# A change to a kernel

A Trainium2 kernel in raw Bass. Each change is traced through the code before it is run; then its result is given, and at the end why.

## The inputs

From the reference program:

~~~python
D_MODEL = 1024
BATCH = 1
SEQ = 1024
DEPTH = 1
MEM_LEN = 256
D_MIX = D_MODEL
GLA_WIDTH = D_MIX // 2
GLA_HEADS = 4
GLA_DV = GLA_WIDTH // GLA_HEADS
GLA_DK = GLA_DV // 2
GLA_KEY_WIDTH = GLA_HEADS * GLA_DK
GATE_RANK = 16
GATE_TAU = 16.0
CHUNK = 64
CONV_WIDTH = D_MIX - GLA_WIDTH
CONV_KERNEL = 31
IN_SIZES = (GLA_KEY_WIDTH, GLA_KEY_WIDTH, GLA_WIDTH, GLA_WIDTH, GATE_RANK, GATE_RANK, 2 * CONV_WIDTH)
IN_WIDTH = sum(IN_SIZES)
XATTN_HEADS = 4
XATTN_DH = D_MODEL // XATTN_HEADS
N_EXPERTS = 32
TOP_K = 4
D_FF_EXPERT = D_MODEL
SWIGLU_ALPHA = 1.702
SWIGLU_LIMIT = 7.0
MOE_BLOCK = 128
RMS_EPS = 1e-6
LN_EPS = 1e-5
kernel_name = "hybrid_gla_conformer_moe_encoder"
_drawn_inputs = setup_inputs
def setup_inputs(seed: int = 0) -> dict:
    key = jax.random.key(seed)
    ks = jax.random.split(key, 32)
    f32 = jnp.float32
    nrm = lambda k, shape, s: jax.random.normal(k, shape, f32) * s
    L = DEPTH
    return {
        "x": nrm(ks[0], (BATCH, SEQ, D_MODEL), 1.0),
        "mem": nrm(ks[1], (BATCH, MEM_LEN, D_MODEL), 1.0),
        "norm_mix_g": 1.0 + nrm(ks[2], (L, D_MODEL), 0.02),
        "w_in": nrm(ks[3], (L, D_MODEL, IN_WIDTH), D_MODEL ** -0.5),
        "gate_w2_fwd": nrm(ks[4], (L, GATE_RANK, GLA_KEY_WIDTH), GATE_RANK ** -0.5),
        "gate_b_fwd": nrm(ks[5], (L, GLA_KEY_WIDTH), 0.1),
        "gate_w2_bwd": nrm(ks[6], (L, GATE_RANK, GLA_KEY_WIDTH), GATE_RANK ** -0.5),
        "gate_b_bwd": nrm(ks[7], (L, GLA_KEY_WIDTH), 0.1),
        "gla_norm_g": 1.0 + nrm(ks[8], (L, GLA_DV), 0.02),
        "conv_w": nrm(ks[9], (L, CONV_KERNEL, CONV_WIDTH), CONV_KERNEL ** -0.5),
        "conv_b": nrm(ks[10], (L, CONV_WIDTH), 0.02),
        "conv_ln_g": 1.0 + nrm(ks[11], (L, CONV_WIDTH), 0.02),
        "conv_ln_b": nrm(ks[12], (L, CONV_WIDTH), 0.02),
        "w_out": nrm(ks[13], (L, D_MIX, D_MODEL), D_MIX ** -0.5),
        "norm_xattn_g": 1.0 + nrm(ks[14], (L, D_MODEL), 0.02),
        "norm_mem_g": 1.0 + nrm(ks[15], (L, D_MODEL), 0.02),
        "xattn_wq": nrm(ks[16], (L, D_MODEL, D_MODEL), D_MODEL ** -0.5),
        "xattn_wk": nrm(ks[17], (L, D_MODEL, D_MODEL), D_MODEL ** -0.5),
        "xattn_wv": nrm(ks[18], (L, D_MODEL, D_MODEL), D_MODEL ** -0.5),
        "xattn_wo": nrm(ks[19], (L, D_MODEL, D_MODEL), D_MODEL ** -0.5),
        "norm_ffn_g": 1.0 + nrm(ks[20], (L, D_MODEL), 0.02),
        "router_w": nrm(ks[21], (L, D_MODEL, N_EXPERTS), D_MODEL ** -0.5),
        "router_b": nrm(ks[22], (L, N_EXPERTS), 0.01),
        "exp_w_up": nrm(ks[23], (L, N_EXPERTS, D_MODEL, 2 * D_FF_EXPERT), D_MODEL ** -0.5),
        "exp_b_up": nrm(ks[24], (L, N_EXPERTS, 2 * D_FF_EXPERT), 0.02),
        "exp_w_down": nrm(ks[25], (L, N_EXPERTS, D_FF_EXPERT, D_MODEL), D_FF_EXPERT ** -0.5),
        "exp_b_down": nrm(ks[26], (L, N_EXPERTS, D_MODEL), 0.02),
        "final_norm_g": 1.0 + nrm(ks[27], (D_MODEL,), 0.02),
    }
def setup_inputs(seed=0):
    import zlib
    import numpy as np
    out = dict(_drawn_inputs(seed))
    spreads = {}
    factors = {'norm_xattn_g': 4.807,
     'norm_mem_g': 3.534,
     'exp_b_up': 5.799,
     'exp_b_down': 17.812,
     'final_norm_g': 9.719,
     'norm_ffn_g': 3.727,
     'router_b': 6.42}
    for name, (base, spread) in spreads.items():
        noise = np.random.default_rng([zlib.crc32(name.encode()), seed]).standard_normal(out[name].shape)
        drawn = base * np.exp(spread * noise) if base else spread * noise
        out[name] = __import__('jax').numpy.asarray(drawn.astype(out[name].dtype))
    for name, factor in factors.items():
        out[name] = (out[name] * factor).astype(out[name].dtype)
    return out
~~~

## The kernel

This version passes the check below. Parts that the changes do not touch are left out, as marked.

~~~python
from contextlib import ExitStack
import concourse.bass as bass
from concourse import mybir
F = mybir.dt.float32
FR = mybir.dt.float32r
BF = mybir.dt.bfloat16
I32 = mybir.dt.int32
U32 = mybir.dt.uint32
U8 = mybir.dt.uint8
ALU = mybir.AluOpType
ACT = mybir.ActivationFunctionType
X = mybir.AxisListType.X
P = 128
S = 1024
D = 1024
KT = D // P
TT = S // P
MT = 2
GH, GDV, GDK = 4, 128, 64
GK = GH * GDK
GW = GH * GDV
CW_ = 512
CT = CW_ // P
TAPS = 31
PAD = TAPS // 2
RANK = 16
TAU = 16.0
XH = 4
XDH = D // XH
# ... lines 30 to 38 left out
TAIL = P // 2
# ... lines 40 to 45 left out
LEVELS = [64, 32, 16, 8, 4, 2, 1]
KIB = 1024
BASE = 16512
def build(nc, A):
    with ExitStack() as ctx:
        def sb(name, shape, dt, kib):
            return nc.alloc_sbuf_tensor_at(name, shape, dt, offset=BASE + int(kib * KIB))
        def sem(name):
            return ctx.enter_context(nc.semaphore(name))
        arena = ctx.enter_context(nc.sbuf_tensor("arena", [P, 212800], U8))
        assert arena is not None
        PS = ctx.enter_context(nc.psum_tensor("PS", [P, 8, 512], F))
        NR = 4
        ring = sb("ring", [P, NR, KT, 256], F, 0)
        xH = sb("xH", [P, KT, S], FR, 32)
        xL = [sb("xL0", [P, 6, S], FR, 149), sb("xL1", [P, 2, S], FR, 181)]
        wiH = [sb(f"wiH{i}", [P, KT, 256], FR, 16 + 8 * i) for i in range(2)]
        wiL = sb("wiL", [P, 2, KT, 256], FR, 0)
        gmb = sb("gmb", [P, D], F, 141)
        o_gla = sb("o_gla", [P, TT, GW], F, 32)
# ... lines 66 to 72 stand in the diff
        kT = sb("kT", [P, 2, S], F, 72)
        v_tm = sb("v_tm", [P, TT, GW], F, 80)
        r_tm = sb("r_tm", [P, TT, GW], F, 96)
        UW = S + 2 * PAD
        u_pad = sb("u_pad", [P, CT, UW], F, 112)
        qxT = sb("qxT", [P, KT, S], F, 149)
        mT = sb("mT", [P, KT, MT * P], F, 173)
        sig = sb("sig", [P, S], F, 129)
        sig_glu = [sig, sb("sig1", [P, S], F, 96)]
        yT = sb("yT", [P, CT, S], F, 133)
# ... lines 83 to 90 stand in the diff
        yL = sb("yL", [P, CT, S], FR, 133)
        wuH = [sb(f"wuH{i}", [P, KT, 256], FR, 120 - 24 * i) for i in range(2)]
# ... lines 93 to 102 left out
        ringL = sb("ringL", [P, NR, KT, 256], FR, 0)
        oxH = sb("oxH", [P, KT, S], FR, 32)
        oxL = sb("oxL", [P, KT, S], FR, 149)
        woH = [sb(f"woH{i}", [P, KT, 256], FR, 96 + 16 * i) for i in range(2)]
        woL = [sb(f"woL{i}", [P, KT, 256], FR, 104 + 16 * i) for i in range(2)]
# ... lines 108 to 114 stand in the diff
        ngb = sb("ngb", [P, GDV], F, 202.25)
# ... lines 116 to 123 stand in the diff
        iot = sb("iot", [P, P], F, 206)
        h3T = sb("h3T", [P, 2, KT, P], F, 96)
# ... lines 126 to 194 left out
        s_const = sem("constants_built")
        s_mask = sem("masks_built")
# ... lines 197 to 203 left out
            norms[n] = {k: sem(f"norm_{n}_{k}") for k in
                        ("stats_by_scalar", "stats_by_vector", "scaled", "turned") + ("drained",) * (n != "z")}
# ... lines 206 to 212 stand in the diff
        s_z, s_zabs, s_zln, s_zmin, s_la, s_scan, s_tot, s_rb, s_dec = (
            sem(n) for n in ("gate_product", "gate_abs", "gate_softplus", "gate_min", "log_decay", "scanned",
                             "totals", "suffix_ready", "window_decay"))
        s_sub, s_ex, s_kq, s_gram, s_sel = (
            sem(n) for n in ("exponent_ready", "decay_ready", "decayed_kq", "gram_product", "scores_selected"))
        s_ket, s_kev, s_U, s_st, s_st0, s_op, s_oe = (
# ... lines 219 to 223 left out
        s_dhi, s_dlp, s_dlv, s_wil = (sem(n) for n in ("dense_hi", "dense_lo_by_pool", "dense_lo_by_vector", "w_in_lo"))
        s_yh, s_yl, s_al = (sem(n) for n in ("y_hi", "y_lo", "a_lo"))
        s_sr, s_osq = sem("r_sigmoid"), sem("o_squares")
# ... lines 227 to 234 left out
        s_gx, s_rk, s_rg, s_oh, s_tm, s_gdt, s_gde, s_bd, s_bdr = (
            sem(n) for n in ("gate_exp", "rank_product", "r_gated", "row_onehot", "token_map_product",
                             "gates_turned", "gates_turned_out", "bias_down_product", "bias_down_added"))
# ... lines 238 to 265 left out
        N_IN, g_out = 11, 19
        SPLIT_BEFORE_TAP = ({7: 5, 15: 6, 23: 7}, {0: 8, 8: 9, 16: 10})
        slot_of = [g % 2 if g < N_IN else g % NR for g in range(len(chunks))]
# ... lines 269 to 272 left out
        def normalised(n):
            h, t = n // TT, n % TT
# ... lines 275 to 280 stand in the diff
            return PS[:, n % 8, 0:width]
# ... lines 282 to 293 left out
        def _(sp):
            sp.dma_start(mem_tm[:], mem_in).then_inc(norms["m"]["loaded"], 16)
            for i in range(4):
                sp.dma_start(xres[:, 2 * i:2 * i + 2, :], x_in[:, 2 * i:2 * i + 2, :]).then_inc(s_xld[i], 16)
            for g, (w, c0) in enumerate(chunks):
                if 2 <= g < N_IN + NR:
                    last = used[min(g, N_IN + 1) - 2]
# ... lines 301 to 306 stand in the diff
                    sp.wait_ge(s_const, 1)
                    fresh_rows = acc_dram[S:S + 2 * P, :].rearrange("(p b) (r c) -> p (b r) c", p=P, c=P)
                    sp.dma_start(fresh_rows, ones[:].unsqueeze(1).broadcast_to(
                        [P, fresh_rows.shape[1], P])).then_inc(s_xre, 16)
                    sp.wait_ge(s_oe, 2 * 16)
                    sp.dma_start(xres[:], x_in).then_inc(s_xre, 16)
# ... lines 313 to 360 left out
            sp.wait_ge(s_out, 16 * TT)
        @block.gpsimd
        def _(pool):
            nc.gpsimd.memset(ones[:], 1.0).then_inc(s_const, 1)
            nc.gpsimd.memset(W2[:], 0.0).then_inc(s_w2z, 1)
            pool.wait_ge(s_const, 1)
            nc.gpsimd.affine_select(out=ident[:], in_=ones[:], compare_op=ALU.is_equal, fill=0.0, base=0,
# ... lines 368 to 382 stand in the diff
                nc.gpsimd.tensor_tensor(ringL[:, slot], ring[:, slot], wuH[c % 2][:].bitcast(F), ALU.subtract
# ... lines 384 to 459 left out
        def _(act):
# ... lines 461 to 470 left out
            def norm_stats(n, src, tiles):
                N = norms[n]
# ... lines 473 to 494 left out
            def drain_memory(groups):
                for n in groups:
                    d = drain("mem", n)
                    dst = kx[:, n, :] if n < 8 else vx[:, n % 2, 256 * ((n - 8) // 2):256 * ((n - 8) // 2 + 1)]
                    nc.scalar.copy(dst, PS[:, 4 + n % 4, 0:256]).then_inc(d, 1)
# ... lines 500 to 566 left out
            for c in range(CT):
                act.wait_ge(s_lnv, 12 + c)
                act.wait_ge(s_lnp, 4)
                nc.scalar.activation(o_gla[:, 2 * c:2 * c + 2, :], yT[:, c, :].rearrange("p (a b) -> p a b", a=2),
                                     ACT.Identity, bias=PV[:, LB + c:LB + c + 1],
                                     scale=PV[:, LG_ + c:LG_ + c + 1]).then_inc(s_lna, 1)
            for c in range(CT):
                act.wait_ge(s_lna, 6 + c)
                nc.scalar.activation(yT[:, c, :], yT[:, c, :], ACT.Sigmoid, bias=PV[:, LB + c:LB + c + 1],
                                     scale=PV[:, LG_ + c:LG_ + c + 1]).then_inc(s_lna, 1)
            def split_w_out(c):
                g = g_out + c
                act.wait_ge(s_ring[slot_of[g]], 16 * fills[g])
                if c == 1:
                    act.wait_ge(s_ov, 6)
                if c >= 2:
                    act.wait_ge(s_mm["out"], TT * (c - 1))
# ... lines 584 to 590 stand in the diff
                    nc.scalar.activation(KQ[:, d, 512 * th:512 * (th + 1)], PS[:, n, :], ACT.Abs,
                                         bias=PV[:, ZB + 2 * d + p:ZB + 2 * d + p + 1]).then_inc(s_zabs, 1)
                act.wait_ge(s_zabs, 4 * (p + 1))
# ... lines 594 to 627 stand in the diff
            for b in range(2):
                for c in range(CT):
                    n = 2 * c + b
                    act.wait_ge(s_at, CT * b + c + 1)
                    nc.scalar.copy(aH[:, c, 512 * b:512 * (b + 1)], PS[:, n, :]).then_inc(s_ae, 1)
# ... lines 633 to 856 left out
        @block.vector
# ... lines 858 to 867 stand in the diff
            nc.vector.tensor_copy(PV[:, 0:NPV], PS[:, 6, 0:NPV]).then_inc(s_pvc, 1)
            nc.vector.tensor_copy(CWT[:], PS[:, 7, 0:TAPS * CT]).then_inc(s_pvc, 1)
            dve.wait_ge(s_pvc, 2)
            def norm_scale(n, src, tiles, g, dst):
                N = norms[n]
# ... lines 873 to 878 left out
                def evac(t):
                    for b in range(2):
                        dve.wait_ge(N["turned"], 2 * t + b + 1)
                        bank = 2 * (t % 4) + b
# ... lines 883 to 895 left out
            def split_norm(n, gain, gains, low_part):
                N = norms[n]
# ... lines 898 to 913 left out
            def x_lo(t):
                cols = slice(P * t, P * (t + 1))
                for b in range(2):
                    dve.wait_ge(s_xh, 2 * t + b + 1)
                    pieces = ((0, 4),) if b == 0 else ((4, 6), (6, 8))
                    for k0, k1 in pieces:
                        dst = xL[0][:, k0:k1, cols] if k0 < 6 else xL[1][:, :, cols]
# ... lines 921 to 930 left out
            def glu_tile(c):
                dve.wait_ge(s_dr["in"], 2 + 8 * (c // 2) + 4 + 2 * (c % 2 + 1))
                uc = u_pad[:, c, PAD:PAD + S]
                nc.vector.tensor_tensor(uc, uc, sig_glu[c % 2][:], ALU.mult).then_inc(s_u, 1)
            for c in range(4):
                w_in_lo(c)
# ... lines 937 to 943 stand in the diff
                for j in range(TAPS):
# ... lines 945 to 978 left out
            for c in range(CT):
                dve.wait_ge(s_lna, 10 + c)
                nc.vector.tensor_tensor(yT[:, c, :].rearrange("p (a b) -> p a b", a=2),
                                        yT[:, c, :].rearrange("p (a b) -> p a b", a=2),
                                        o_gla[:, 2 * c:2 * c + 2, :], ALU.mult).then_inc(s_lnv, 1)
            rg = r_tm[:].rearrange("p w (h c) -> p (w h) c", h=GH)
            def y_lo(i):
                dve.wait_ge(s_yh, 2 - i)
                two = slice(2 * i, 2 * i + 2)
# ... lines 988 to 996 stand in the diff
                    dve.wait_ge(s_zabs, 4 * p + n + 1)
                    nc.vector.tensor_scalar(EX[:, d, 512 * th:512 * (th + 1)], PS[:, n, :],
# ... lines 999 to 1015 stand in the diff
                nc.vector.tensor_copy(TTd[:, 0, 1, :], ends(Rb[:])).then_inc(s_tot, 1)
# ... lines 1017 to 1080 stand in the diff
                    dve.wait_ge(s_U, 14 * p + n + 1)
                    if n >= 2:
                        dve.wait_ge(s_st, 14 * p + n - 1)
# ... lines 1084 to 1104 stand in the diff
            nc.vector.tensor_scalar(st8[:, 1, :], st8[:, 0, :], 1.0 / GDV, RMS_EPS, ALU.mult, ALU.add
                                    ).then_inc(s_ov, 1)
            dve.wait_ge(s_oa, 1)
            nc.vector.reciprocal(st8[:, 3, :], st8[:, 2, :]).then_inc(s_ov, 1)
            dve.wait_ge(s_ov, 2)
            dve.wait_ge(s_rg, 2)
            half = TT * GH // 2
# ... lines 1112 to 1188 left out
            N = norms["z"]
# ... lines 1190 to 1471 left out
        def _(pe):
# ... lines 1473 to 1477 left out
            def norm_turn(n, tiles):
                N = norms[n]
# ... lines 1480 to 1510 left out
            def chunk_rows():
                nonlocal g, n
                pe.wait_ge(s_wil, g + 1)
                for t in range(TT):
                    split_group(n, bank_groups(n, 256), True, slice(0, 256), slice(P * t, P * (t + 1)))
                    n += 1
# ... lines 1517 to 1526 stand in the diff
                    for k in range(KT):
                        w = ring[:, slot_of[g], k, :]
                        if c < 4:
                            lhs, rhs = w[:, P * i:P * (i + 1)], mT[:, k, :]
                        else:
# ... lines 1532 to 1538 stand in the diff
                chunk_T()
            for c in range(4):
                chunk_rows()
            pe.wait_ge(s_dr["in"], 58)
            pe.wait_ge(s_cv, TAPS * CT)
# ... lines 1544 to 1548 left out
            pe.wait_ge(s_lna, CT)
            for th in range(2):
                for c in range(CT):
                    ins = pe.matmul(PS[:, 2 + th, :], ones[:], o_gla[:, 2 * c + th, :],
# ... lines 1553 to 1602 stand in the diff
                        pe.wait_ge(s_st, 14 * p + i - 3)
# ... lines 1604 to 1622 stand in the diff
                for c in range(CT):
                    for i in range(4):
                        ins = pe.transpose(PS[:, 2 * c + b, P * i:P * (i + 1)],
                                           o_gla[:, 4 * b + i, P * c:P * (c + 1)], ident[:])
# ... lines 1627 to 1898 left out
~~~

## The check

Each version is built for the chip and then run in the instruction-level simulator with its race detector on. The run must end, and the outputs must be finite and agree with the reference within bounds. A version can fail by a data race, a semaphore race, a deadlock, NaN or inf, wrong values, a read of memory that it has not written, or a refusal by the build. The simulator fills memory that was never written with NaN and refuses most reads of bytes that still belong to an earlier tile.

## Change 1, to the kernel above

~~~diff
--- before.py
+++ after.py
@@ -66,7 +66,8 @@
         EX = sb("EX", [P, 2, S], F, 48)
         KQ = sb("KQ", [P, 2, S], F, 56)
         KQ2 = sb("KQ2", [P, 2, S], F, 120)
-        KEt = sb("KEt", [P, 4, 512], F, 48)
+        KEt = sb("KEt", [P, 4, 512], F, 173)
+        KQf1 = sb("KQf1", [P, 2, S], F, 0)
         SR = sb("SR", [P, TT, GW], F, 157)
         xres = sb("xres", [P, TT, D], F, 64)
         qT = sb("qT", [P, 2, S], F, 64)
@@ -83,8 +84,9 @@
         mem_tm = sb("mem_tm", [P, MT, D], F, 133)
         Bf = sb("Bf", [P, S], F, 149)
         Rb = sb("Rb", [P, S], F, 153)
-        Ssc = sb("Ssc", [P, 2, TT, P], F, 157)
-        ST = sb("ST", [P, 2, TT, P], F, 165)
+        Ssc = [sb("Ssc0", [P, 2, TT, P], F, 157), sb("Ssc1", [P, 2, TT, P], F, 16)]
+        Dsc = sb("Dsc", [P, 2, TT, 32], F, 193)
+        ST = [sb("ST0", [P, 2, TT, P], F, 165), sb("ST1", [P, 2, TT, P], F, 8)]
         aH = sb("aH", [P, CT, S], FR, 149)
         aL = sb("aL", [P, CT, S], FR, 48)
         yH = [sb(f"yH{i}", [P, 2, S], FR, 165 + 24 * i) for i in range(2)]
@@ -108,7 +110,7 @@
         ident = sb("ident", [P, P], F, 197)
         ones = sb("ones", [P, P], F, 197.5)
         before = sb("before", [P, P], F, 198)
-        masks = sb("masks", [P, 7, P], U8, 198.5)
+        masks = sb("masks", [P, 5, 32], U8, 198.5)
         W2 = sb("W2", [2 * RANK, 2, GK], F, 199.5)
         PV = sb("PV", [P, 64], F, 201.5)
         CWT = sb("CWT", [P, TAPS * CT], F, 201.75)
@@ -116,8 +118,8 @@
         st8 = sb("st8", [P, 4, 32], F, 202.75)
         TTd = sb("TTd", [P, 2, 2, TT], F, 203.25)
         smx = sb("smx", [P, 4, 4], F, 203.4375)
-        xor = sb("xor", [P, P], I32, 203.5)
-        mtmp = sb("mtmp", [P, P], F, 204)
+        xor = sb("xor", [P, 32], I32, 203.5)
+        mtmp = sb("mtmp", [P, 32], F, 204)
         PVr = sb("PVr", [64, P], F, 204.5)
         CWr = sb("CWr", [TAPS * CT, P], F, 205)
         pid = sb("pid", [P, 8], F, 205.5)
@@ -206,7 +208,7 @@
         norms["m"]["loaded"] = sem("memory_loaded")
         s_mm = {k: sem(f"{k}_product") for k in ("mem", "in", "out", "q", "o")}
         s_dr = {k: sem(f"{k}_drained") for k in ("mem", "in", "out", "q", "o")}
-        s_pad = sem("margins_zeroed")
+        s_plc = sem("scores_placed")
         s_u = sem("glu_ready")
         s_cv = sem("conv_tap")
         s_lnp, s_lna, s_lnv = sem("ln_by_tensor"), sem("ln_by_scalar"), sem("ln_by_vector")
@@ -275,6 +277,25 @@
             return 4 * TT * h + min(4 * t + 6, 4 * TT)
         def score_bank(n):
             return PS[:, n % 3, 0:256]
+        DIAG = (0, 3, 4, 5, 6, 7)
+        def exps_of(p, step):
+            base = {"ends": (14, 18), "starts": (16, 20)}
+            return base[step][p] if step in base else (0, 22)[p] + 2 * step
+        def differences_of(p, step):
+            return (14, 16)[p] if step == "ends" else (0, 18)[p] + 2 * step
+        def products_of(p, step):
+            base = {"ends": (8, 10), "starts": (9, 11)}
+            return base[step][p] if step in base else (0, 11)[p] + step + 1
+        def decayed_q(p):
+            return (kT[:, 0, :], qT[:, 0, :]) if p == 0 else (KQf1[:, 0, :], KQf1[:, 1, :])
+        def value_banks(p, w):
+            return 4 + 2 * (w % 2) if p == 0 else 2 * (w % 4)
+        STEPS_AFTER = {3: (0, 4), 4: (4, 8), 5: (8, 12), 6: (12, 14)}
+        def gram_banks(L):
+            return 2 * (L % 2)
+        def diag_scores(L, rows=slice(0, P)):
+            b = gram_banks(L)
+            return PS[rows, b:b + 2, 0:256].rearrange("p h (w c) -> p h w c", w=TT)
         GM, ZB, CB, LG_, LB = 0, 8, 12, 16, 20
         NPV = 24
         def bank_groups(n, width=512):
@@ -301,6 +322,8 @@
                     sp.wait_ge(s_mm[last[0]], last[1])
                 elif g >= NR:
                     sp.wait_ge(s_mm[used[g - NR][0]], used[g - NR][1])
+                if g == g_out + 1:
+                    sp.wait_ge(s_op, 32)
                 sp.dma_start(ring[:, slot_of[g]], w[:, c0:c0 + 256].rearrange("(k p) n -> p k n", p=P)
                              ).then_inc(s_ring[slot_of[g]], 16)
                 if g == 18 + NR:
@@ -368,15 +391,15 @@
                                     pattern=[[-1, P]], channel_multiplier=1).then_inc(s_const, 1)
             nc.gpsimd.affine_select(out=before[:], in_=ones[:], compare_op=ALU.is_gt, fill=0.0, base=0,
                                     pattern=[[1, P]], channel_multiplier=-1).then_inc(s_const, 1)
-            nc.gpsimd.iota(xor[:], pattern=[[1, P]], base=0, channel_multiplier=0).then_inc(s_const, 1)
-            nc.gpsimd.iota(mtmp[:].bitcast(I32), pattern=[[0, P]], base=0, channel_multiplier=1).then_inc(s_const, 1)
+            nc.gpsimd.iota(xor[:], pattern=[[1, 32]], base=0, channel_multiplier=0).then_inc(s_const, 1)
+            nc.gpsimd.iota(mtmp[:].bitcast(I32), pattern=[[0, 32]], base=0, channel_multiplier=1).then_inc(s_const, 1)
             nc.gpsimd.iota(pid[:], pattern=[[P, 8]], base=1, channel_multiplier=1,
                            allow_small_or_imprecise_dtypes=True).then_inc(s_const, 1)
             nc.gpsimd.iota(iot[:], pattern=[[1, P]], base=0, channel_multiplier=0,
                            allow_small_or_imprecise_dtypes=True).then_inc(s_const, 1)
             for c in range(CT):
-                nc.gpsimd.memset(u_pad[:, c, 0:PAD], 0.0).then_inc(s_pad, 1)
-                nc.gpsimd.memset(u_pad[:, c, PAD + S:UW], 0.0).then_inc(s_pad, 1)
+                nc.gpsimd.memset(u_pad[:, c, 0:PAD], 0.0).then_inc(s_const, 1)
+                nc.gpsimd.memset(u_pad[:, c, PAD + S:UW], 0.0).then_inc(s_const, 1)
             def w_out_lo(c):
                 pool.wait_ge(s_dhi, N_IN + c + 1)
                 slot = slot_of[g_out + c]
@@ -584,7 +607,9 @@
                 nc.scalar.copy(wuH[c % 2][:], ring[:, slot_of[g]]).then_inc(s_dhi, 1)
             def split_y(i):
                 nc.scalar.copy(yH[i][:], yT[:, 2 * i:2 * i + 2, :]).then_inc(s_yh, 1)
-            for p in range(2):
+            def softplus(p):
+                if p:
+                    act.wait_ge(s_gram, 16)
                 for n in range(4):
                     d, th = n // 2, n % 2
                     act.wait_ge(s_z, 4 * p + n + 1)
@@ -594,34 +619,94 @@
                 nc.scalar.activation(KQ[:], KQ[:], ACT.Exp, scale=-1.0).then_inc(s_zln, 1)
                 act.wait_ge(s_zln, 2 * p + 1)
                 nc.scalar.activation(KQ[:], KQ[:], ACT.Ln, bias=1.0).then_inc(s_zln, 1)
-                drain_memory(range(8 * p, 8 * p + 4))
-                if p == 0:
-                    nc.scalar.activation(SR[:], r_tm[:], ACT.Sigmoid).then_inc(s_sr, 1)
+            def window_decays(p):
                 act.wait_ge(s_tot, 2 * (p + 1))
                 nc.scalar.activation(TTd[:, 1], TTd[:, 0], ACT.Exp, scale=1.0 / TAU).then_inc(s_dec, 1)
-                for l in range(8):
-                    act.wait_ge(s_sub, 8 * p + l + 1)
-                    nc.scalar.activation(EX[:], EX[:], ACT.Exp, scale=1.0 / TAU).then_inc(s_ex, 1)
-                    if l == 0:
-                        drain_memory(range(8 * p + 4, 8 * p + 8))
-                    if l == 7:
-                        for b in range(4):
-                            act.wait_ge(s_ket, 4 * p + b + 1)
-                            nc.scalar.copy(KEt[:, b, :], PS[:, b, :]).then_inc(s_kev, 1)
-                act.wait_ge(s_U, 14 * (p + 1))
-                nc.scalar.activation(EX[:, 0, :], Bf[:], ACT.Exp, scale=1.0 / TAU)
+            def exps(p, step):
+                for i in range(2):
+                    act.wait_ge(s_sub, differences_of(p, step) + i + 1)
+                    nc.scalar.activation(EX[:, i, :], EX[:, i, :], ACT.Exp, scale=1.0 / TAU).then_inc(s_ex, 1)
+            def exps_from_starts(p):
+                act.wait_ge(s_kq, products_of(p, "ends"))
+                nc.scalar.activation(EX[:, 0, :], Bf[:], ACT.Exp, scale=1.0 / TAU).then_inc(s_ex, 1)
                 nc.scalar.activation(EX[:, 1, :], Rb[:], ACT.Exp, scale=1.0 / TAU).then_inc(s_ex, 1)
+            def place_halves(p):
+                act.wait_ge(s_gram, 2 * (8 * p + 2))
+                for hh in range(2):
+                    for h in range(2):
+                        rows, cols = slice(64 * h, 64 * (h + 1)), slice(64 * (1 - h), 64 * (2 - h))
+                        ins = nc.scalar.copy(Ssc[p][rows, hh, :, cols], PS[rows, gram_banks(1) + hh, :].rearrange(
+                            "p (w c) -> p w c", w=TT))
+                ins.then_inc(s_plc, 1)
+            def place_quarters(p):
+                act.wait_ge(s_gram, 2 * (8 * p + 3))
+                for q in range(4):
+                    rows, other = slice(32 * q, 32 * (q + 1)), q ^ 1
+                    ins = nc.scalar.copy(Ssc[p][rows, :, :, 32 * other:32 * (other + 1)], diag_scores(2, rows))
+                ins.then_inc(s_plc, 1)
+            def place_diagonal(p):
+                act.wait_ge(s_sel, 6 * (p + 1))
+                for q in range(4):
+                    rows = slice(32 * q, 32 * (q + 1))
+                    ins = nc.scalar.copy(Ssc[p][rows, :, :, rows], Dsc[rows, :, :, :])
+                ins.then_inc(s_plc, 1)
+            def keys_turned(p):
                 if p:
-                    act.wait_ge(s_lnv, 19)
-                    split_y(1)
-                    split_w_out(0)
-                for n in range(16):
-                    act.wait_ge(s_op, 16 * p + n + 1)
-                    w, hh = n // 2, n % 2
-                    h = 2 * p + hh
-                    nc.scalar.activation(sig[:, P * (n % 8):P * (n % 8 + 1)], PS[:, n % 4, 0:P], ACT.Square,
-                                         accum_out=st8[:, 0, GH * w + h:GH * w + h + 1]).then_inc(s_osq, 1)
-                    nc.scalar.copy(o_gla[:, w, GDV * h:GDV * (h + 1)], PS[:, n % 4, 0:P]).then_inc(s_oe, 1)
+                    act.wait_ge(s_U, 14)
+                for b in range(4):
+                    act.wait_ge(s_ket, 4 * p + b + 1)
+                    nc.scalar.copy(KEt[:, b, :], PS[:, 4 + b, :]).then_inc(s_kev, 1)
+            def drain_values(p, windows):
+                for w in windows:
+                    for hh in range(2):
+                        h, bank = 2 * p + hh, value_banks(p, w) + hh
+                        act.wait_ge(s_op, 16 * p + 2 * w + hh + 1)
+                        sq = (2 * w + hh) % 8
+                        nc.scalar.activation(sig[:, P * sq:P * (sq + 1)], PS[:, bank, 0:P], ACT.Square,
+                                             accum_out=st8[:, 0, GH * w + h:GH * w + h + 1]).then_inc(s_osq, 1)
+                        nc.scalar.copy(o_gla[:, w, GDV * h:GDV * (h + 1)], PS[:, bank, 0:P]).then_inc(s_oe, 1)
+            softplus(0)
+            drain_memory(range(4))
+            nc.scalar.activation(SR[:], r_tm[:], ACT.Sigmoid).then_inc(s_sr, 1)
+            drain_memory(range(4, 8))
+            window_decays(0)
+            for l in range(7):
+                exps(0, l)
+                if l == 2:
+                    place_halves(0)
+                if l == 3:
+                    place_quarters(0)
+                if l >= 3:
+                    drain_memory((5 + l,))
+            exps(0, "ends")
+            drain_memory((12,))
+            place_diagonal(0)
+            drain_memory((13,))
+            exps_from_starts(0)
+            drain_memory((14, 15))
+            keys_turned(0)
+            softplus(1)
+            window_decays(1)
+            exps(1, "ends")
+            exps_from_starts(1)
+            drain_values(0, range(4))
+            exps(1, 0)
+            exps(1, 1)
+            drain_values(0, (4, 5))
+            exps(1, 2)
+            place_halves(1)
+            drain_values(0, (6, 7))
+            exps(1, 3)
+            place_quarters(1)
+            keys_turned(1)
+            for l in range(4, 7):
+                exps(1, l)
+            place_diagonal(1)
+            act.wait_ge(s_lnv, 19)
+            act.wait_ge(s_plc, 6)
+            split_y(1)
+            split_w_out(0)
+            drain_values(1, range(TT))
             act.wait_ge(s_ov, 1)
             nc.scalar.activation(st8[:, 2, :], st8[:, 1, :], ACT.Sqrt).then_inc(s_oa, 1)
             split_y(0)
@@ -858,10 +943,12 @@
         def _(dve):
             dve.wait_ge(s_const, 5)
             nc.vector.tensor_tensor(xor[:], xor[:], mtmp[:].bitcast(I32), ALU.bitwise_xor).then_inc(s_mask, 1)
-            for l, s in enumerate(LEVELS):
-                dve.wait_ge(s_mask, 2 * l + 1)
+            dve.wait_ge(s_mask, 1)
+            nc.vector.tensor_scalar(xor[:], xor[:], 31, None, ALU.bitwise_and).then_inc(s_mask, 1)
+            for l, s in enumerate(LEVELS[2:]):
+                dve.wait_ge(s_mask, 2 * l + 2)
                 nc.vector.tensor_scalar(mtmp[:], xor[:], float(2 * s), None, ALU.is_lt).then_inc(s_mask, 1)
-                dve.wait_ge(s_mask, 2 * l + 2)
+                dve.wait_ge(s_mask, 2 * l + 3)
                 nc.vector.scalar_tensor_tensor(out=masks[:, l, :], in0=xor[:], scalar=float(s), in1=mtmp[:],
                                                op0=ALU.is_ge, op1=ALU.mult).then_inc(s_mask, 1)
             dve.wait_ge(s_pvt, 2)
@@ -937,7 +1024,7 @@
             glu_tile(0)
             glu_tile(1)
             w_in_lo(4)
-            dve.wait_ge(s_pad, 2 * CT)
+            dve.wait_ge(s_const, 7 + 2 * CT)
             cv = 0
             for c2 in range(2):
                 dve.wait_ge(s_u, 2 * c2 + 2)
@@ -988,9 +1075,10 @@
                 nc.vector.tensor_tensor(yL[:, two, :], yT[:, two, :], yH[i][:].bitcast(F), ALU.subtract
                                         ).then_inc(s_yl, 1)
             dve.wait_ge(s_par, 10 * 16)
-            for p in range(2):
-                if p:
-                    dve.wait_ge(s_kq, 9 * p)
+            wins = lambda ap: ap.rearrange("p (w c) -> p w c", w=TT)
+            ends = lambda ap: wins(ap)[:, :, P - 1:P].rearrange("p w c -> p (w c)")
+            tot = lambda d: TTd[:, 0, d, :].unsqueeze(2).broadcast_to([P, TT, P])
+            def gate_minima(p):
                 for n in range(4):
                     d, th = n // 2, n % 2
                     dve.wait_ge(s_z, 4 * p + n + 1)
@@ -999,17 +1087,16 @@
                                             PV[:, ZB + 2 * d + p:ZB + 2 * d + p + 1], 0.0,
                                             ALU.add, ALU.min).then_inc(s_zmin, 1)
                 dve.wait_ge(s_zmin, 4 * (p + 1))
+            def cumulated(p):
                 dve.wait_ge(s_zln, 2 * (p + 1))
                 nc.vector.tensor_tensor(EX[:], EX[:], KQ[:], ALU.subtract).then_inc(s_la, 1)
                 dve.wait_ge(s_la, p + 1)
-                for d, dst in ((0, Bf), (1, Rb)):
+                for d, to in ((0, Bf), (1, Rb)):
                     for w in range(TT):
-                        nc.vector.tensor_tensor_scan(out=dst[:, P * w:P * (w + 1)], data0=ones[:],
+                        nc.vector.tensor_tensor_scan(out=to[:, P * w:P * (w + 1)], data0=ones[:],
                                                      data1=EX[:, d, P * w:P * (w + 1)], initial=0.0,
                                                      op0=ALU.mult, op1=ALU.add).then_inc(s_scan, 1)
                 dve.wait_ge(s_scan, 16 * (p + 1))
-                wins = lambda ap: ap.rearrange("p (w c) -> p w c", w=TT)
-                ends = lambda ap: wins(ap)[:, :, P - 1:P].rearrange("p w c -> p (w c)")
                 if p:
                     dve.wait_ge(s_st, 14 * p)
                 nc.vector.tensor_copy(TTd[:, 0, 0, :], ends(Bf[:])).then_inc(s_tot, 1)
@@ -1017,64 +1104,52 @@
                 dve.wait_ge(s_tot, 2 * (p + 1))
                 nc.vector.tensor_tensor(Rb[:], EX[:, 1, :], Rb[:], ALU.subtract).then_inc(s_rb, 1)
                 dve.wait_ge(s_rb, 2 * p + 1)
-                tot = lambda d: TTd[:, 0, d, :].unsqueeze(2).broadcast_to([P, TT, P])
                 nc.vector.tensor_tensor(wins(Rb[:]), wins(Rb[:]), tot(1), ALU.add).then_inc(s_rb, 1)
                 dve.wait_ge(s_rb, 2 * p + 2)
-                def exponents(l):
-                    s = LEVELS[l]
-                    v3 = lambda ap: ap.rearrange("p (g h c) -> p g h c", h=2, c=s)
-                    bref = v3(Bf[:])[:, :, 0, s - 1:s].broadcast_to([P, S // (2 * s), s])
-                    rref = v3(Rb[:])[:, :, 1, 0:1].broadcast_to([P, S // (2 * s), s])
-                    B_, R_, K_, Q_ = v3(Bf[:]), v3(Rb[:]), v3(EX[:, 0, :]), v3(EX[:, 1, :])
-                    nc.vector.tensor_tensor(K_[:, :, 0, :], bref, B_[:, :, 0, :], ALU.subtract)
-                    nc.vector.tensor_tensor(K_[:, :, 1, :], rref, R_[:, :, 1, :], ALU.subtract)
-                    nc.vector.tensor_tensor(Q_[:, :, 0, :], R_[:, :, 0, :], rref, ALU.subtract)
-                    nc.vector.tensor_tensor(Q_[:, :, 1, :], B_[:, :, 1, :], bref, ALU.subtract).then_inc(s_sub, 1)
-                def select(l):
-                    for b in range(4):
-                        hh, half = b // 2, b % 2
-                        L = 8 * p + l
-                        dve.wait_ge(s_gram, 4 * L + b + 1)
-                        if l and b == 0:
-                            dve.wait_ge(s_sel, 4 * L)
-                        scores = Ssc[:, hh, 4 * half:4 * half + 4, :]
-                        products = PS[:, 4 * (L % 2) + b, :].rearrange("p (w c) -> p w c", w=4)
-                        if l == 0:
-                            ins = nc.vector.tensor_copy(scores, products)
-                        else:
-                            ins = nc.vector.copy_predicated(
-                                scores, masks[:, l - 1:l, :].broadcast_to([P, 4, P]), products)
-                        ins.then_inc(s_sel, 1)
-                exponents(0)
-                if p == 0:
-                    dve.wait_ge(s_sr, 1)
-                    dve.wait_ge(s_dr["in"], 58)
-                    nc.vector.tensor_tensor(r_tm[:], r_tm[:], SR[:], ALU.mult).then_inc(s_rg, 1)
-                dve.wait_ge(s_rg, 1)
-                for l in range(7):
-                    dve.wait_ge(s_ex, 9 * p + l + 1)
-                    if l >= 2:
-                        dve.wait_ge(s_gram, 32 * p + 4 * l)
-                    dst = (KQ, KQ2)[l % 2]
-                    nc.vector.tensor_tensor(dst[:, 0, :], EX[:, 0, :], kT[:, p, :], ALU.mult)
-                    nc.vector.tensor_tensor(dst[:, 1, :], EX[:, 1, :], qT[:, p, :], ALU.mult).then_inc(s_kq, 1)
-                    dve.wait_ge(s_kq, 9 * p + l + 1)
-                    if l < 6:
-                        exponents(l + 1)
-                    else:
-                        nc.vector.tensor_tensor(wins(EX[:, 0, :]), tot(0), wins(Bf[:]), ALU.subtract)
-                        nc.vector.tensor_tensor(wins(EX[:, 1, :]), tot(1), wins(Rb[:]),
-                                                ALU.subtract).then_inc(s_sub, 1)
-                    select(l)
-                dve.wait_ge(s_ex, 9 * p + 8)
-                nc.vector.tensor_tensor(KQ2[:, 0, :], EX[:, 0, :], kT[:, p, :], ALU.mult)
-                nc.vector.tensor_tensor(KQ2[:, 1, :], EX[:, 1, :], kT[:, p, :], ALU.mult).then_inc(s_kq, 1)
-                select(7)
-                nc.vector.memset(ST[:, 0, 0, :], 0.0).then_inc(s_st0, 1)
-                nc.vector.memset(ST[:, 1, TT - 1, :], 0.0).then_inc(s_st0, 1)
+            def exponents(l):
+                s = LEVELS[l]
+                v3 = lambda ap: ap.rearrange("p (g h c) -> p g h c", h=2, c=s)
+                bref = v3(Bf[:])[:, :, 0, s - 1:s].broadcast_to([P, S // (2 * s), s])
+                rref = v3(Rb[:])[:, :, 1, 0:1].broadcast_to([P, S // (2 * s), s])
+                B_, R_, K_, Q_ = v3(Bf[:]), v3(Rb[:]), v3(EX[:, 0, :]), v3(EX[:, 1, :])
+                nc.vector.tensor_tensor(K_[:, :, 0, :], bref, B_[:, :, 0, :], ALU.subtract)
+                nc.vector.tensor_tensor(K_[:, :, 1, :], rref, R_[:, :, 1, :], ALU.subtract).then_inc(s_sub, 1)
+                nc.vector.tensor_tensor(Q_[:, :, 0, :], R_[:, :, 0, :], rref, ALU.subtract)
+                nc.vector.tensor_tensor(Q_[:, :, 1, :], B_[:, :, 1, :], bref, ALU.subtract).then_inc(s_sub, 1)
+            def exponents_to_ends():
+                nc.vector.tensor_tensor(wins(EX[:, 0, :]), tot(0), wins(Bf[:]), ALU.subtract).then_inc(s_sub, 1)
+                nc.vector.tensor_tensor(wins(EX[:, 1, :]), tot(1), wins(Rb[:]), ALU.subtract).then_inc(s_sub, 1)
+            def select(p, l):
+                L = 8 * p + l
+                dve.wait_ge(s_gram, 2 * (L + 1))
+                if l == 0:
+                    if p:
+                        dve.wait_ge(s_plc, 3 * p)
+                    ins = nc.vector.tensor_copy(Dsc[:], diag_scores(L))
+                else:
+                    dve.wait_ge(s_sel, 6 * p + DIAG.index(l))
+                    mask = masks[:, l - 3:l - 2, :].unsqueeze(1).broadcast_to([P, 2, TT, 32])
+                    ins = nc.vector.copy_predicated(Dsc[:], mask, diag_scores(L))
+                ins.then_inc(s_sel, 1)
+            def decayed(p, step, to, k, q):
+                dve.wait_ge(s_ex, exps_of(p, step) + 1)
+                nc.vector.tensor_tensor(to[0], EX[:, 0, :], k, ALU.mult)
+                dve.wait_ge(s_ex, exps_of(p, step) + 2)
+                nc.vector.tensor_tensor(to[1], EX[:, 1, :], q, ALU.mult).then_inc(s_kq, 1)
+                dve.wait_ge(s_kq, products_of(p, step))
+            def keys_to_ends(p):
+                if p:
+                    dve.wait_ge(s_ket, 4)
+                decayed(p, "ends", (KQ2[:, 0, :], KQ2[:, 1, :]), kT[:, p, :], kT[:, p, :])
+            def queries_from_starts(p):
+                decayed(p, "starts", decayed_q(p), qT[:, p, :], qT[:, p, :])
+            def empty_states(p):
+                nc.vector.memset(ST[p][:, 0, 0, :], 0.0).then_inc(s_st0, 1)
+                nc.vector.memset(ST[p][:, 1, TT - 1, :], 0.0).then_inc(s_st0, 1)
                 dve.wait_ge(s_st0, 2 * (p + 1))
                 dve.wait_ge(s_dec, p + 1)
-                for n in range(14):
+            def states(p, first, last):
+                for n in range(first, last):
                     d = n % 2
                     w = n // 2 if d == 0 else TT - 1 - n // 2
                     to = w + 1 if d == 0 else w - 1
@@ -1084,21 +1159,60 @@
                     for hh in range(2):
                         a, b = GDK * hh, GDK * (hh + 1)
                         ins = nc.vector.scalar_tensor_tensor(
-                            out=ST[a:b, d, to, :], in0=ST[a:b, d, w, :], scalar=TTd[a:b, 1, d, w:w + 1],
+                            out=ST[p][a:b, d, to, :], in0=ST[p][a:b, d, w, :], scalar=TTd[a:b, 1, d, w:w + 1],
                             in1=PS[a:b, 4 + n % 4, P * hh:P * (hh + 1)], op0=ALU.mult, op1=ALU.add)
                     ins.then_inc(s_st, 1)
-                dve.wait_ge(s_ex, 9 * p + 9)
-                nc.vector.tensor_tensor(KQ[:, 0, :], EX[:, 0, :], qT[:, p, :], ALU.mult)
-                nc.vector.tensor_tensor(KQ[:, 1, :], EX[:, 1, :], qT[:, p, :], ALU.mult).then_inc(s_kq, 1)
-                if p == 0:
-                    nc.vector.tensor_tensor(rg, rg, ngb[:].unsqueeze(1).broadcast_to([P, TT * GH, GDV]), ALU.mult
-                                            ).then_inc(s_rg, 1)
+            gate_minima(0)
+            cumulated(0)
+            exponents(0)
+            dve.wait_ge(s_sr, 1)
+            dve.wait_ge(s_dr["in"], 58)
+            nc.vector.tensor_tensor(r_tm[:], r_tm[:], SR[:], ALU.mult).then_inc(s_rg, 1)
+            dve.wait_ge(s_rg, 1)
+            for l in range(7):
+                if l >= 2:
+                    dve.wait_ge(s_gram, 2 * l)
+                to = (KQ, KQ2)[l % 2]
+                decayed(0, l, (to[:, 0, :], to[:, 1, :]), kT[:, 0, :], qT[:, 0, :])
+                if l < 6:
+                    exponents(l + 1)
                 else:
-                    y_lo(1)
-                    dve.wait_ge(s_dhi, N_IN + 1)
-                    slot = slot_of[g_out]
-                    nc.vector.tensor_tensor(ringL[:, slot], ring[:, slot], wuH[0][:].bitcast(F), ALU.subtract
-                                            ).then_inc(s_wil, 1)
+                    exponents_to_ends()
+                if l in DIAG:
+                    select(0, l)
+            keys_to_ends(0)
+            select(0, 7)
+            queries_from_starts(0)
+            gate_minima(1)
+            empty_states(0)
+            states(0, 0, 14)
+            nc.vector.tensor_tensor(rg, rg, ngb[:].unsqueeze(1).broadcast_to([P, TT * GH, GDV]), ALU.mult
+                                    ).then_inc(s_rg, 1)
+            cumulated(1)
+            exponents_to_ends()
+            keys_to_ends(1)
+            queries_from_starts(1)
+            exponents(0)
+            empty_states(1)
+            for l in range(7):
+                if l >= 2:
+                    dve.wait_ge(s_gram, 2 * (8 + l))
+                if l == 1:
+                    dve.wait_ge(s_ket, 8)
+                to = (KQ, KQ2)[l % 2]
+                decayed(1, l, (to[:, 0, :], to[:, 1, :]), kT[:, 1, :], qT[:, 1, :])
+                if l < 6:
+                    exponents(l + 1)
+                if l in DIAG:
+                    select(1, l)
+                if l in STEPS_AFTER:
+                    states(1, *STEPS_AFTER[l])
+            select(1, 7)
+            y_lo(1)
+            dve.wait_ge(s_dhi, N_IN + 1)
+            slot = slot_of[g_out]
+            nc.vector.tensor_tensor(ringL[:, slot], ring[:, slot], wuH[0][:].bitcast(F), ALU.subtract
+                                    ).then_inc(s_wil, 1)
             og = o_gla[:].rearrange("p w (h c) -> p (w h) c", h=GH)
             dve.wait_ge(s_oe, 32)
             dve.wait_ge(s_osq, 32)
@@ -1517,10 +1631,10 @@
                 g += 1
             norm_turn("m", MT)
             norm_turn("x", TT)
-            def memory_chunk(c):
+            def memory_chunk(c, halves=(0, 1)):
                 nonlocal g
                 pe.wait_ge(s_ring[slot_of[g]], 16 * fills[g])
-                for i in range(2):
+                for i in halves:
                     m = 2 * c + i
                     if m >= 4:
                         pe.wait_ge(s_dr["mem"], m - 3)
@@ -1532,7 +1646,8 @@
                             lhs, rhs = mT[:, k, P * i:P * (i + 1)], w
                         ins = pe.matmul(PS[:, 4 + m % 4, 0:256], lhs, rhs, start=(k == 0), stop=(k == KT - 1))
                     ins.then_inc(s_mm["mem"], 1)
-                g += 1
+                if halves[-1] == 1:
+                    g += 1
             n = 0
             chunk_T(fts=1)
             for c in range(6):
@@ -1553,50 +1668,52 @@
                                     start=(c == 0), stop=(c == CT - 1))
                 ins.then_inc(s_lnp, 1)
             pe.wait_ge(s_lnv, 10)
-            for p in range(2):
-                if p:
-                    pe.wait_ge(s_oe, 16 * p)
+            def gates(p):
                 for i in range(4):
                     d, th = i // 2, i % 2
                     pe.matmul(PS[:, i, :], W2[:, d, P * p:P * (p + 1)], gT[:, 512 * th:512 * (th + 1)],
                               start=True, stop=True).then_inc(s_z, 1)
-                if p:
-                    pe.wait_ge(s_st, 14 * p)
-                memory_chunk(4 * p)
-                memory_chunk(4 * p + 1)
-                for l in range(8):
-                    L = 8 * p + l
-                    if l == 0:
-                        pe.wait_ge(s_zmin, 4 * (p + 1))
-                        pe.wait_ge(s_zabs, 4 * (p + 1))
-                    else:
-                        pe.wait_ge(s_kq, 9 * p + l)
-                        if l >= 2:
-                            pe.wait_ge(s_sel, 4 * (L - 1))
-                    K_, Q_ = (kT[:, p, :], qT[:, p, :]) if l == 0 else (
-                        (KQ, KQ2)[(l - 1) % 2][:, i, :] for i in range(2))
-                    for b in range(4):
-                        hh, half = b // 2, b % 2
-                        for w in range(4):
-                            a = slice(P * (4 * half + w), P * (4 * half + w + 1))
+            def scores(p, l):
+                L = 8 * p + l
+                if l == 0:
+                    pe.wait_ge(s_zmin, 4 * (p + 1))
+                    pe.wait_ge(s_zabs, 4 * (p + 1))
+                else:
+                    pe.wait_ge(s_kq, products_of(p, l - 1))
+                    if l in (3, 4):
+                        pe.wait_ge(s_plc, 3 * p + l - 2)
+                    elif l >= 2:
+                        pe.wait_ge(s_sel, 6 * p + DIAG.index(l - 2) + 1)
+                K_, Q_ = (kT[:, p, :], qT[:, p, :]) if l == 0 else (
+                    (KQ, KQ2)[(l - 1) % 2][:, i, :] for i in range(2))
+                size = 64 if l == 1 else 32
+                for w in range(TT):
+                    for q in range(P // size):
+                        partner = q ^ 1 if l in (1, 2) else q
+                        for hh in range(2):
                             hp = slice(GDK * hh, GDK * (hh + 1))
-                            ins = pe.matmul(PS[:, 4 * (L % 2) + b, P * w:P * (w + 1)], K_[hp, a], Q_[hp, a],
-                                            start=True, stop=True)
-                        ins.then_inc(s_gram, 1)
-                    if l == 0:
-                        memory_chunk(4 * p + 2)
-                        memory_chunk(4 * p + 3)
-                        pe.wait_ge(s_dr["mem"], 8 * (p + 1))
-                pe.wait_ge(s_kq, 9 * p + 8)
-                pe.wait_ge(s_sel, 32 * (p + 1))
+                            keys = slice(P * w + size * q, P * w + size * (q + 1))
+                            queries = slice(P * w + size * partner, P * w + size * (partner + 1))
+                            ins = pe.matmul(PS[size * q:size * (q + 1), gram_banks(L) + hh, size * w:size * (w + 1)],
+                                            K_[hp, keys], Q_[hp, queries], start=True, stop=True)
+                            if w == TT - 1 and q == P // size - 1:
+                                ins.then_inc(s_gram, 1)
+            def turn_keys(p):
+                pe.wait_ge(s_kq, products_of(p, "ends"))
+                if p == 0:
+                    pe.wait_ge(s_dr["mem"], 16)
+                else:
+                    pe.wait_ge(s_oe, 16)
                 for b in range(4):
                     for i in range(4):
                         m = 4 * b + i
-                        ins = pe.transpose(PS[:, b, P * i:P * (i + 1)],
+                        ins = pe.transpose(PS[:, 4 + b, P * i:P * (i + 1)],
                                            KQ2[:, m // TT, P * (m % TT):P * (m % TT + 1)], ident[:])
                     ins.then_inc(s_ket, 1)
-                pe.wait_ge(s_kev, 4 * (p + 1))
-                for i in range(14):
+            def updates(p, first, last):
+                if first == 0:
+                    pe.wait_ge(s_kev, 4 * (p + 1))
+                for i in range(first, last):
                     d = i % 2
                     w = i // 2 if d == 0 else TT - 1 - i // 2
                     if i >= 4:
@@ -1604,19 +1721,58 @@
                     m = TT * d + w
                     pe.matmul(PS[:, 4 + i % 4, 0:256], KEt[:, m // 4, P * (m % 4):P * (m % 4 + 1)],
                               v_tm[:, w, 256 * p:256 * (p + 1)], start=True, stop=True).then_inc(s_U, 1)
-                pe.wait_ge(s_kq, 9 * p + 9)
-                pe.wait_ge(s_st, 14 * (p + 1))
-                for i in range(16):
-                    w, hh = i // 2, i % 2
-                    h = 2 * p + hh
-                    if i >= 4:
-                        pe.wait_ge(s_oe, 16 * p + i - 3)
-                    o = PS[:, i % 4, 0:P]
-                    hp = slice(GDK * hh, GDK * (hh + 1))
+            def values(p, windows):
+                for w in windows:
+                    if w == 0:
+                        pe.wait_ge(s_kq, products_of(p, "starts"))
+                        pe.wait_ge(s_st, 14 * (p + 1))
+                        pe.wait_ge(s_plc, 3 * (p + 1))
+                    ahead = 2 if p == 0 else 4
+                    if w >= ahead:
+                        pe.wait_ge(s_oe, 16 * p + 2 * (w - ahead) + 2)
                     tw = slice(P * w, P * (w + 1))
-                    pe.matmul(o, Ssc[:, hh, w, :], v_tm[:, w, P * h:P * (h + 1)], start=True, stop=False)
-                    pe.matmul(o, KQ[hp, 0, tw], ST[hp, 0, w, :], start=False, stop=False)
-                    pe.matmul(o, KQ[hp, 1, tw], ST[hp, 1, w, :], start=False, stop=True).then_inc(s_op, 1)
+                    o = [PS[:, value_banks(p, w) + hh, 0:P] for hh in range(2)]
+                    for hh in range(2):
+                        h = 2 * p + hh
+                        pe.matmul(o[hh], Ssc[p][:, hh, w, :], v_tm[:, w, P * h:P * (h + 1)], start=True, stop=False)
+                    for d in range(2):
+                        for hh in range(2):
+                            hp = slice(GDK * hh, GDK * (hh + 1))
+                            ins = pe.matmul(o[hh], decayed_q(p)[d][hp, tw], ST[p][hp, d, w, :], start=False,
+                                            stop=d == 1)
+                            if d == 1:
+                                ins.then_inc(s_op, 1)
+            gates(0)
+            memory_chunk(0)
+            memory_chunk(1)
+            scores(0, 0)
+            memory_chunk(2)
+            memory_chunk(3)
+            for l in range(1, 8):
+                scores(0, l)
+                memory_chunk(4 + (l - 1) // 2, ((l - 1) % 2,))
+            memory_chunk(7, (1,))
+            turn_keys(0)
+            pe.wait_ge(s_sel, 6)
+            gates(1)
+            updates(0, 0, 14)
+            scores(1, 0)
+            values(0, range(4))
+            scores(1, 1)
+            values(0, (4, 5))
+            scores(1, 2)
+            values(0, (6, 7))
+            turn_keys(1)
+            scores(1, 3)
+            updates(1, 0, 4)
+            scores(1, 4)
+            updates(1, 4, 8)
+            scores(1, 5)
+            updates(1, 8, 12)
+            scores(1, 6)
+            updates(1, 12, 14)
+            scores(1, 7)
+            values(1, range(TT))
             pe.wait_ge(s_oe, 32)
             for b in range(2):
                 pe.wait_ge(s_ov, 4 + 2 * b)
~~~

### Trace

1. The diff, hunk by hunk.
- Buffers: `KEt` moves from 48 to 173. `KQf1` goes to 0. `Ssc` and `ST` become pairs (157/16 and 165/8). `Dsc` is new at 193. `masks`, `xor` and `mtmp` shrink to 32 columns.
- Semaphores: `s_pad` goes and `s_plc` comes. The helpers `exps_of`, `differences_of`, `products_of`, `decayed_q`, `value_banks`, `gram_banks` and `diag_scores` are added.
- SP: `wait_ge(s_op, 32)` before the load of g = 20.
- Pool: narrower iotas, and margin memsets that now raise `s_const`.
- ACT: the loop over p becomes functions and an explicit order, with `s_ex` raised twice per step.
- DVE: mask building, `s_const` 15, and the p loop cut into functions. `s_sub` rises twice per step, `s_gram` counts 2 per step and `s_sel` counts 6 per p.
- PE: half-chunk `memory_chunk`, block `scores`, `turn_keys` in banks 4-7, `updates`, `values`, and a new interleaved order.

2. Masks and constants. Pool raises `s_const` for ones, ident, before, xor, mtmp, pid and iot (7), then 8 margins, so 15 = `7 + 2 * CT`. `s_mask` is 1 after the xor and 2 after the AND. Level 0 waits 2 then 3, level 1 waits 4 then 5, and the last waits 10 then 11. `LEVELS[2:]` has 5 entries for 5 mask rows, and `select` uses row `l - 3`. Any consumer of `s_mask` in the left-out parts cannot be seen.

3. Ring overlays. A slot is 8 KiB, so `KQf1`, `ST1` and `Ssc1` occupy slots 0, 1 and 2. Memory chunks are g = 11..18, and the last in those slots are 16, 17 and 18. PE consumes all of them before `gates(1)`, and the writes to all three buffers come after waits that PE meets later than that. Would the `w_out` loads overwrite live data? g = 19 is slot 3, which is untouched. g = 20, 21 and 22 stand behind `sp.wait_ge(s_op, 32)`. Closed by that line.

4. Other overlays. `KEt` at 173 shares bytes with `mT`. Its first write waits `s_ket`, raised after all memory matmuls on PE, whose matmuls complete in program order (the Trainium skill, PSUM page). `Ssc0` shares with `SR`. `place_halves(0)` follows `exps(0, 2)`, whose `s_sub` increment follows `dve.wait_ge(s_rg, 1)`. `Dsc` (193-195) lies under `yH[1]` (189-197), and `split_y(1)` waits `s_plc` 6. `kx` and `vx` are placed in lines left out, so their earlier drain cannot be tested.

5. Scores. Level 1 writes 64-row blocks against the opposite half, level 2 writes 32-row blocks against `q ^ 1`, and the others write the diagonal blocks. For each row block of 32 the placements cover 64 + 32 + 32 columns, so `Ssc` is complete. Row tile 0 writes bank `gram_banks(L)` and row tile 64 writes the next bank. The PSUM page warns of different row tiles in one bank, and `gram_banks(L) + hh` keeps these two apart.

6. Counts for p = 0. `s_ex`: levels 0..13, ends 14-15, starts 16-17. `s_sub`: levels to 14, ends to 16. `s_kq`: levels 1..7, ends 8, starts 9. These match `exps_of`, `differences_of` and `products_of`.

7. Can p = 0 deadlock on the memory halves? Group m = 12 waits `s_dr["mem"]` 9, and drain 8 follows `exps(0, 3)`. m = 13 waits 10, m = 14 waits 11 and m = 15 waits 12, supplied after `exps(0, 4)`, `exps(0, 5)` and `exps(0, 6)`. `exps(0, 6)` needs `s_sub` 14, which follows `decayed(0, 5)`, needing `s_gram` 10, the end of `scores(0, 4)`. That end comes before the m = 12 wait. `select(0, 7)` needs `s_gram` 16, behind only m = 13. `turn_keys(0)` waits 16 drains, and ACT makes them before `keys_turned(0)`. No cycle.

8. p = 0 into p = 1. `queries_from_starts(0)` overwrites `kT[:, 0, :]` and then `qT[:, 0, :]`. PE read both in `scores(0, 0)`, covered by earlier `s_gram` waits, and `keys_to_ends(0)` waited its `s_kq`. The first product reads qT before the second overwrites it. `gates(1)` waits `s_sel` 6, so banks 0-3 are free. `softplus(1)` writes KQ after `s_gram` 16, the last read of KQ. `values(0)` has `s_st` 14, `s_plc` 3 and `s_kq` 9 available.

9. Counts for p = 1. DVE runs `keys_to_ends(1)` (`s_kq` 10), `queries_from_starts(1)` (11), level 0 (12), level 1 (13), up to level 6 (18). `keys_to_ends(1)` writes `KQ2` after `s_ket` 4, which `turn_keys(0)` supplies.

10. `KQ2` now holds the keys-to-ends of p = 1 until PE turns them, and level 1 also goes to `KQ2`, since `(KQ, KQ2)[l % 2]` with l = 1. Who protects it? DVE has, before that product:
`if l == 1: dve.wait_ge(s_ket, 8)`.
`s_ket` is raised only in `turn_keys`, 4 per call, so 8 needs `turn_keys(1)` to finish.

11. Where does PE reach `turn_keys(1)`? Its order is `scores(1, 0)`, `values(0, range(4))`, `scores(1, 1)`, `values(0, (4, 5))`, `scores(1, 2)`, `values(0, (6, 7))`, `turn_keys(1)`. In `scores(1, 2)` the line is `pe.wait_ge(s_kq, products_of(p, l - 1))`. `products_of(1, 1)` = 11 + 1 + 1 = 13.

12. Is 13 reachable without `s_ket` 8? After level 0, `s_kq` is 12. The next increment is in `decayed(1, 1, ...)`, which stands after the `s_ket` 8 wait in DVE's stream. No other engine raises `s_kq`. PE waits for 13 with `s_ket` at 4, and DVE waits for 8 with `s_kq` at 12. Both streams are in order, so neither passes.

13. Does everything before the cycle proceed? `scores(1, 1)` needs `s_kq` 12. `decayed(1, 0)` needs `s_ex` 24, from `exps(1, 0)` after `drain_values(0, range(4))`, which needs `s_op` 8 and is met by `values(0, range(4))`. `select(1, 0)` needs `s_gram` 18 and `s_plc` 3, both met. `values(0, (4, 5))` needs `s_oe` up to 8, met by the first four windows' drains. ACT then runs `exps(1, 1)` from `s_sub` 22 and drains windows 4 and 5. In `exps(1, 2)` it waits for `s_sub` 23, which DVE never raises. All three engines stop.

14. Remaining places. `updates(1, ...)`, the `STEPS_AFTER` groups (0-4, 4-8, 8-12, 12-14) and `values(1)` agree in count, but lie behind the stall. The builder's encoding of the immediate 31 in the bitwise AND is not shown.

15. Weighing. The cycle between the `s_ket` 8 wait on DVE and the `s_kq` 13 wait on PE is met on every schedule. No race or illegal operand was found before it, so the forecast is a deadlock at level 1 of the second head pair.

Verdict before the run: it deadlocks (chance of passing: 3 in 100).

### Result

The version deadlocked.

~~~text
DeadlockException: Deadlock detected!
simulate(): machine quiescent with 30 timeline(s) still parked — deadlock:
  core 0 I-1183: parked on SemWait { wait: SyncWait { sync_type: semaphore, id: 159, ant_name: Some("exponent_ready"), wait_mode: sem_ge_imm, wait_value: Some(23), wait_reg: None }, receive_overhead_ns: 8 }
  core 0 I-245: parked on SemWait { wait: SyncWait { sync_type: semaphore, id: 169, ant_name: Some("gla_product"), wait_mode: sem_ge_imm, wait_value: Some(32), wait_reg: None }, receive_overhead_ns: 0 }
[cut]
~~~

## Trying a fix

Steps 10 to 13 found it: the wait for `exponent_ready` 23 is ACT's in `exps(1, 2)`, behind DVE's `s_ket` 8; `gla_product` 32 is SP's downstream wait. The message is cut. A repair must turn the keys before `scores(1, 2)`, hence drain windows 6 and 7 before `exps(1, 2)`.

~~~diff
--- before.py
+++ after.py
@@ -694,7 +694,7 @@
             exps(1, 1)
             drain_values(0, (4, 5))
+            drain_values(0, (6, 7))
             exps(1, 2)
             place_halves(1)
-            drain_values(0, (6, 7))
             exps(1, 3)
             place_quarters(1)
@@ -1761,7 +1761,7 @@
             scores(1, 1)
             values(0, (4, 5))
-            scores(1, 2)
             values(0, (6, 7))
             turn_keys(1)
+            scores(1, 2)
             scores(1, 3)
             updates(1, 0, 4)
~~~

`values(0, (6, 7))` needs `s_oe` 10 and 12, which the drains of windows 4 and 5 supply. The moved drains bring `s_oe` 16, so `turn_keys(1)` raises `s_ket` to 8 and DVE reaches `s_kq` 13. Banks 4-7 are drained before the transposes; `scores(1, 3)` still waits for `place_halves(1)`. No count changes. The remaining risk is an overlay or a left-out consumer that the deadlock hid, such as `kx` or `vx`. Chance of passing: 82 in 100.

The patched version passed the check.

The run confirms the cure on the simulator; on a chip it was not run. The orders of PE and ACT moved together, and by the printed waits neither hunk would do alone. With PE's alone, ACT would wait in `exps(1, 2)` for `s_sub` 23, while `turn_keys(1)` waited for `s_oe` 16, which ACT would raise only later. With ACT's alone, `scores(1, 2)` would still wait for `s_kq` 13 ahead of `turn_keys(1)`. Neither half was run by itself. Given up are `scores(1, 2)` before windows 6 and 7 and `exps(1, 2)` before their drains. "A repair must turn the keys before `scores(1, 2)`" is too strong: separate bytes for those keys would also serve. That `gla_product` names `s_op` was a guess at a left-out line.

## Why change 1 failed

The rule, from the code, is that in-order streams must not each wait for an increment that stands behind the other's wait. Before the change, one loop on PE and one on DVE turned each p's keys before the next p wrote `KQ2`, so the reuse needed no such wait. A chip would hang as well: the Trainium skill, in its page on debugging hangs, lists unsatisfiable semaphore waits as a cause.

The trace in hindsight. Steps 10 to 12 decided it and hold. Step 13 named ACT's place, `exps(1, 2)`, before the run printed it. Step 9's count holds too: p = 0 gives `s_kq` 9, and p = 1 level 1 makes 13. The result confirms that execution got past p = 0 to that point. Step 12's "No other engine raises `s_kq`" rests on the printed lines only, since parts are left out. Step 14's doubt about the immediate 31 and step 4's about `kx` and `vx` are eased in the simulator by the patched version, which keeps those lines; on a chip they are not run.

To carry over. When a reordering lets a buffer outlive its old phase and a wait is added to protect its reuse, find where the other engine makes that increment and check that no wait before it needs, directly or through a third engine, a product behind the new wait.
